# A change to a kernel

A Trainium2 kernel in raw Bass. Each change is traced through the code before it is run; then its result is given, and at the end why.

## The inputs

From the reference program:

~~~python
D_MODEL = 1024
BATCH = 1
SEQ = 512
DEPTH = 1
DEC_BATCH = 8
DEC_SEQ = 8
PAST_LEN = 2048
PAGE_SIZE = 128
D_MIX = D_MODEL
A_HEADS = 4
A_DK = 128
A_DV = 128
A_WIDTH = A_HEADS * A_DV
B_HEADS = 8
B_DH = 64
B_WIDTH = B_HEADS * B_DH
IDX_HEADS = 16
IDX_DIM = 64
TOPK_MAX = 256
ROPE_THETA = 500000.0
B_ROT = B_DH // 4
IDX_ROT = IDX_DIM // 4
HGRN_CHUNK = 64
Q_BLOCK = 128
LN_EPS = 1e-5
ALPHA = (2.0 * DEPTH) ** 0.25
BETA = (8.0 * DEPTH) ** -0.25
IN_WIDTHS = (A_HEADS * A_DK, A_HEADS * A_DK, A_WIDTH, A_WIDTH,
             B_WIDTH, B_WIDTH, B_WIDTH, B_WIDTH,
             IDX_HEADS * IDX_DIM, IDX_DIM, IDX_HEADS)
IN_OFFSETS = tuple(sum(IN_WIDTHS[: i + 1]) for i in range(len(IN_WIDTHS) - 1))
D_IN = sum(IN_WIDTHS)
kernel_name = "hymba_hgrn2_dsa_deepnorm_step"
_drawn_inputs = setup_inputs
def setup_inputs(seed: int = 0) -> dict:
    key = jax.random.key(seed)
    ks = jax.random.split(key, 16)
    n_pages = PAST_LEN // PAGE_SIZE
    n_used = DEC_BATCH * n_pages
    n_pool = (n_used * 5) // 4
    f32 = jnp.float32
    nrm = lambda k, shape, s: s * jax.random.normal(k, shape, f32)
    page_table = jax.random.permutation(ks[0], n_pool)[:n_used].reshape(DEC_BATCH, n_pages).astype(jnp.int32)
    return {
        "x_prompt": nrm(ks[1], (BATCH, SEQ, D_MODEL), 1.0),
        "x_sample": nrm(ks[2], (DEC_BATCH, DEC_SEQ, D_MODEL), 1.0),
        "cache_k": nrm(ks[3], (n_pool, DEPTH, PAGE_SIZE, B_HEADS, B_DH), 1.0),
        "cache_v": nrm(ks[4], (n_pool, DEPTH, PAGE_SIZE, B_HEADS, B_DH), 1.0),
        "cache_kidx": nrm(ks[5], (n_pool, DEPTH, PAGE_SIZE, IDX_DIM), 1.0),
        "state_hgrn": nrm(ks[6], (DEPTH, DEC_BATCH, A_HEADS, A_DK, A_DV), 0.5),
        "page_table": page_table,
        "w_in": nrm(ks[7], (DEPTH, D_MODEL, D_IN), D_MODEL ** -0.5),
        "hgrn_lb_logits": nrm(ks[8], (DEPTH + 1, A_HEADS * A_DK), 0.5),
        "hgrn_norm_g": 1.0 + nrm(ks[9], (DEPTH, A_DV), 0.02),
        "idx_norm_g": 1.0 + nrm(ks[10], (DEPTH, IDX_DIM), 0.02),
        "idx_norm_b": nrm(ks[11], (DEPTH, IDX_DIM), 0.02),
        "w_out": nrm(ks[12], (DEPTH, D_MIX, D_MODEL), BETA * D_MIX ** -0.5),
        "ln_g": 1.0 + nrm(ks[13], (DEPTH, D_MODEL), 0.02),
        "ln_b": nrm(ks[14], (DEPTH, D_MODEL), 0.02),
    }
def setup_inputs(seed=0):
    import zlib
    import numpy as np
    out = dict(_drawn_inputs(seed))
    spreads = {}
    factors = {'cache_k': 3.409,
     'cache_v': 2.709,
     'cache_kidx': 2.885,
     'hgrn_norm_g': 23.886,
     'idx_norm_b': 2.765,
     'ln_g': 7.447,
     'ln_b': 7.844}
    for name, (base, spread) in spreads.items():
        noise = np.random.default_rng([zlib.crc32(name.encode()), seed]).standard_normal(out[name].shape)
        drawn = base * np.exp(spread * noise) if base else spread * noise
        out[name] = __import__('jax').numpy.asarray(drawn.astype(out[name].dtype))
    for name, factor in factors.items():
        out[name] = (out[name] * factor).astype(out[name].dtype)
    return out
~~~

## The kernel

This version passes the check below. Parts that the changes do not touch are left out, as marked.

~~~python
from contextlib import ExitStack
import numpy as np
import concourse.bass as bass
from concourse import mybir
ALU = mybir.AluOpType
ACT = mybir.ActivationFunctionType
F32 = mybir.dt.float32
BF16 = mybir.dt.bfloat16
I32 = mybir.dt.int32
U8 = mybir.dt.uint8
AX = mybir.AxisListType
P = 128
D = 1024
SEQ = 512
NSEQ, NNEW = 8, 8
NS = NSEQ * NNEW
TOK = SEQ + NS
NT = SEQ // P
KC = D // P
HA = 4
HB, DH = 8, 64
HI = 16
PAGE, NPG = 128, 16
PAST = PAGE * NPG
W2 = HB * DH
LS = PAST + NS
TOPK_P, TOPK_S = min(256, SEQ // 4), min(256, (PAST + NNEW) // 4)
G_QA, G_FA, G_IA, G_GA = 0, 512, 1024, 1536
G_QB, G_KB, G_VB, G_GB, G_QI, G_KI = 2048, 2560, 3072, 3584, 4096, 5120
# ... lines 30 to 32 left out
TAKEN = -3.0e38
MASKED = -1.0e30
LEVELS = [0, 1, 2, 4, 8, 16, 32]
CH = 64
# ... lines 37 to 82 left out
    def add(self, ins):
        ins.then_inc(self.sem, 1)
        self.n = self.n + 1
# ... lines 86 to 90 left out
def hybrid_step(nc, x_prompt, x_sample, cache_k, cache_v, cache_kidx, state_hgrn, page_table,
# ... lines 92 to 95 left out
    w_rows = w_in[0].rearrange("(c p) n -> p c n", p=P)
# ... lines 97 to 99 left out
    with ExitStack() as ctx:
# ... lines 101 to 117 left out
        pages = sb("pages", [1, NSEQ * NPG], I32)
# ... lines 119 to 126 left out
        bias_s = sb("bias_s", [NS, LS], BF16)
        small = sb("small", [P, 192])
        gn = sb("gn", [P, P])
        wbuf = sb("wbuf", [P, 2, KC, 512])
# ... lines 131 to 133 left out
        def carve(n):
            a = at[0]
            at[0] += n
            assert at[0] <= ARENA, at[0]
            return arena[:, a:a + n]
        psum = ctx.enter_context(nc.psum_tensor("banks", [P, 8, 512], F32))
# ... lines 140 to 164 left out
        S = carve(LS)[0:NS]
# ... lines 166 to 181 left out
        w_got = sems("w_got", 2)
# ... lines 183 to 190 left out
        tr2, tr2_act, tr2_dve = sem("tr2"), sem("tr2_act"), sem("tr2_dve")
# ... lines 192 to 204 left out
        GROUPS = [(G_KI, 80), (G_QI, 512), (G_QI + 512, 512), (G_VB, 512), (G_KB, 512), (G_QB, 512), (G_GB, 512),
                  (G_IA, 512), (G_GA, 512)]
        WB = (0, 1, 0, 1, 0, 1, 0, 0, 0)
        WCOUNT = (0, 1, 1, 2, 2, 3, 3, 3 + KC, 3 + 2 * KC)
        GB_, IA_, GA_ = 6, 7, 8
# ... lines 210 to 216 left out
        def tiles(g, first, last):
            return [(g, t) for t in range(first, last)]
# ... lines 219 to 222 left out
        FIRST_TILE = {g: [x for x in ORDER if x[0] == g][0] for g in range(1, GB_)}
        LAST_TILE = {g: [x for x in ORDER if x[0] == g][-1] for g in range(1, GB_)}
# ... lines 225 to 236 left out
        ia, ga = aT[:, :, 0:W2], aT[:, :, W2:D]
        probs = [carve(2 * P) for _ in range(2)]
        pT = [carve(2 * P) for _ in range(2)]
# ... lines 240 to 246 stand in the diff
        at[0] = SCORES
        v_buf = [carve(4 * W2).rearrange("p (g n) -> p g n", n=W2) for _ in range(2)]
        masks = carve(W2).bitcast(BF16)
        mark, marks_t, low = (carve(32) for _ in range(3))
        row_sums = [carve(32) for _ in range(2)]
        qst = arena[:, 23040:23040 + 2 * W2]
# ... lines 253 to 260 left out
        nmx, sums, cexp = ([v[:, a:a + 5] for v in seq] for a in (0, 5, 10))
        nmax, total, rtotal = ([v[:, a:a + 1] for v in seq] for a in (15, 16, 17))
        scaled = [v[:, 18:23] for v in seq]
# ... lines 264 to 270 stand in the diff
        sig_ok = sem("sig_ok")
        kg_ok, new_in, masks_got, q_zero = sem("kg_ok"), sem("new_in"), sem("masks_got"), sem("q_zero")
        turned_new, diag_ok, qdiag_ok = sem("turned_new"), sem("diag_ok"), sem("qdiag_ok")
        qk, mx, ex = sem("qk"), sem("mx"), sem("ex")
        p_tr, p_ev, pv = sem("p_tr"), sem("p_ev"), sem("pv")
        nm_ok, c_ok, o_ok = sem("nm_ok"), sem("c_ok"), sem("o_ok")
        qbd_ok, banks_ok = sem("qbd_ok"), sem("banks_ok")
        FB, SB0, PTB, OB, MB = 0, 3, 5, 6, 7
        M_S, M_O, M_P = slice(64, 128), slice(128, 256), slice(256, 384)
        NPAGES = cache_k.shape[0]
        HALF = TOK // 2
        NG = 4 * NSEQ
        FEATURES = [4, 5, 6, 7, 0, 1, 2, 3]
        BY_TOKEN = {g: [(g, t, h) for t in range(NT) for h in range(2)] + [(g, NT, 0)] for g in (GB_, IA_)}
        UNITS = (BY_TOKEN[GB_][2:] + [("f", i, h) for i in FEATURES[:4] for h in range(2)] + BY_TOKEN[IA_]
                 + [("f", i, h) for i in FEATURES[4:] for h in range(2)])
        assert len(UNITS) == NG
        FILLS = ([(GB_, t) for t in range(NT + 1)] + [("f", i, h) for i in FEATURES[:4] for h in range(2)]
                 + [(IA_, t) for t in range(NT + 1)] + [("f", i, h) for i in FEATURES[4:] for h in range(2)]
                 + [(GA_, t) for t in range(NT + 1)])
        FILL_NO = {x: n for n, x in enumerate(FILLS)}
        def q_no(n):
# ... lines 293 to 308 stand in the diff
        at[0] = KEEP2
        xr = [carve(D) for _ in range(2)]
        assert at[0] <= LOADED
        at[0] = LOADED
        fg, pairs, qE = (carve(4 * TOK).rearrange("p (h n) -> p h n", h=HA) for _ in range(3))
# ... lines 314 to 321 left out
        for b in [2 ** i for i in range(3, 8) if 2 ** i <= CH]:
            n = HA * ((TOK if b <= NNEW else SEQ) // b)
# ... lines 324 to 330 left out
        states = [carve(HA * P) for _ in range(2)]
        seqcols = carve(NSEQ * NS)
        apart_v, apart_q = carve(NSEQ * P), [carve(NSEQ * NS) for _ in range(2)]
# ... lines 334 to 404 left out
        def load_x_half(e, h, which):
            w = slice(h * W2, (h + 1) * W2)
            for t in which:
                e.dma_start(xin[0:ROWS[t], t, w], (xp_rows[t] if t < NT else xs_rows)[:, w]
                            ).then_inc(x_half[h] if t == 0 else x_in[t], 16)
        def load_w(e, g):
            c0, w = GROUPS[g]
            e.dma_start(wbuf[:, WB[g], :, 0:w], w_rows[:, :, c0:c0 + w]).then_inc(w_got[WB[g]], 16)
        with nc.Block() as block:
            @block.sync
            def _(sp):
                sp.dma_start(pages[:], page_table.rearrange("s g -> (s g)").rearrange("(a n) -> a n", a=1)).then_inc(pages_in, 16)
# ... lines 417 to 422 left out
                for dst, src in ((sameq, c_sameq), (own, c_own), (pick_f, c_pick), (tri, c_tri)):
                    sp.dma_start(dst[:], src).then_inc(const_in, 16)
                for a in range(2):
                    for h in range(HA):
                        sp.dma_start(lbl[:, a, h:h + 1], hgrn_lb_logits[a, h * P:(h + 1) * P].unsqueeze(1)).then_inc(lb_in, 16)
# ... lines 428 to 435 stand in the diff
                        sp.dma_start(qst[32 * a:32 * a + 32, t * W2:(t + 1) * W2],
# ... lines 437 to 464 stand in the diff
                sp.dma_start(seqcols, c_seqcols).then_inc(par_in, 16)
                sp.wait_ge(o_ok, NSEQ)
# ... lines 467 to 470 left out
                sp.wait_ge(fill, len(FILLS))
# ... lines 472 to 501 left out
            def pe_project(pe, order, then=None):
                for g, t in order:
                    n = SLOT[g, t]
                    w = GROUPS[g][1]
                    if FIRST_TILE[g] == (g, t):
                        pe.wait_ge(w_got[WB[g]], 16 * WCOUNT[g])
# ... lines 508 to 520 left out
            def _(pe):
# ... lines 522 to 612 left out
                def turn_queries(g, t):
# ... lines 614 to 616 left out
                    for job in query_jobs(t):
                        if job >= 2:
                            pe.wait_ge(qi_tr_ev, job - 1)
                        for c in range(4):
                            c0 = (4 * (job % 2) + c) * P
# ... lines 622 to 632 left out
                def turn(x, bank):
                    n = TURN_NO[x]
                    src, t = (k_tok, q_tok)[x[0] == "q"], x[1]
                    pe.wait_ge(roped, ROPED_Q[t] if x[0] == "q" else ROPED_QI + t + 1)
                    pe.wait_ge(tr2_act, min(n, 6))
# ... lines 638 to 655 left out
                def logits(n):
# ... lines 657 to 665 left out
                    page = masks[:, (4 * (s // 4) + g) * P:(4 * (s // 4) + g + 1) * P]
                    pe.matmul(bank, pick4[:, s % 4 * P:(s % 4 + 1) * P], page.unsqueeze(1).to_broadcast([P, 2, P]),
                              start=True, stop=False, skip_group_check=True)
                    pe.wait_ge(kg_ok, 2 * n + 2)
                    for u in range(2):
                        for e in range(2):
                            for j in range(4):
                                d = 4 * j + 2 * u + e
                                mm = pe.matmul(bank[32 * j:32 * j + 32, u * P:(u + 1) * P],
                                               qdiag[s % 2][:, d].rearrange("p b q -> p (b q)"), kg_v[n % 2][:, d],
                                               start=False, stop=(e == 1), skip_group_check=True)
                    mm.then_inc(qk, 1)
                def logits_new(s):
# ... lines 679 to 681 left out
                    pe.matmul(bank, pick[:, s * P:(s + 1) * P], bias_s[:, PAST:LS], start=True, stop=False,
                              skip_group_check=True)
                    for j in range(4):
                        mm = pe.matmul(bank[32 * j:32 * j + 16, :], queries(s, j), kT[:, j, SEQ:TOK],
                                       start=False, stop=(j == 3), skip_group_check=True)
                    mm.then_inc(qk, 1)
# ... lines 688 to 700 stand in the diff
                    for i in range(4):
                        for j in range(4):
                            mm = pe.matmul(psum[32 * j:32 * j + 16, OB, g * P:(g + 1) * P],
                                           pT[n % 2][:, (4 * j + i) * 16:(4 * j + i) * 16 + 16],
                                           v_buf[n % 2][:, i, j * P:(j + 1) * P], start=(i == 0), stop=(i == 3),
                                           skip_group_check=True)
                    mm.then_inc(v_free, 1)
                def turn_probs_new(s):
# ... lines 709 to 715 stand in the diff
                    mm.then_inc(pv, 1)
                def feature_half(i, half, chunks):
                    n, m = FILL_NO["f", i, half], FEATURES.index(i)
                    if chunks[0] == 0:
                        pe.wait_ge(wf_in[m % 2], 16 * (m // 2) + 16)
                        pe.wait_ge(fill_ev, n)
                    for c in chunks:
                        mm = pe.matmul(psum[:, FB, 0:HALF], w_f[m % 2][:, c, :], xT[:, c, half * HALF:(half + 1) * HALF],
                                       start=(c == 0), stop=(c == KC - 1), skip_group_check=True)
                    if chunks[-1] == KC - 1:
                        mm.then_inc(fill, 1)
                def token_tile(g, t, chunks, bank=FB, free=None):
                    n = FILL_NO[g, t]
                    if chunks[0] == 0:
                        pe.wait_ge(w_got[WB[g]], 16 * WCOUNT[g])
                        pe.wait_ge(fill_ev, n if free is None else free)
                    split = 2 if t == NT else 1
                    for c in chunks:
                        for a in range(split):
                            mm = pe.matmul(psum[a * NS:a * NS + ROWS[t], bank, 0:512 // split],
                                           xT[:, c, t * P:t * P + ROWS[t]],
                                           wbuf[:, WB[g], c, a * 512 // split:(a + 1) * 512 // split],
                                           start=(c == 0), stop=(c == KC - 1), skip_group_check=(split == 2))
                    if chunks[-1] == KC - 1:
                        mm.then_inc(fill, 1)
                def unit(n, part):
                    kind, i, h = UNITS[n]
                    if kind == "f":
                        feature_half(i, h, range(4 * part, 4 * part + 4))
                    elif i == NT:
                        token_tile(kind, i, range(4 * part, 4 * part + 4))
                    else:
                        token_tile(kind, i, range(4 * h + 2 * part, 4 * h + 2 * part + 2))
                everything = range(KC)
                pe.wait_ge(proj_ev, max(n for n in range(len(ORDER)) if n % PB == FB) + 1)
                token_tile(GB_, 0, everything)
                pe.wait_ge(prelu, 3 * HI)
                for t in range(NT):
                    turn(("q", t), SB0 + 1 + t)
                pe.wait_ge(proj_ev, len(ORDER))
# ... lines 756 to 777 stand in the diff
                        values(n - 1)
                    if n and n % 4 == 0:
                        values_new(n // 4 - 1)
                token_tile(GA_, 1, everything, 1, 0)
                def level_job(n):
# ... lines 783 to 785 left out
                    if n == 0:
                        pe.wait_ge(fill_ev, FILL_NO[GA_, 1] + 1)
# ... lines 788 to 795 left out
                    for h in range(HA):
                        for a in range(2 if c < NT else 1):
                            c0 = c * P + a * CH
                            mm = pe.matmul(psum[a * CH:(a + 1) * CH, 1 + n % 2, h * CH:(h + 1) * CH], kk[:, h, c0:c0 + CH],
                                           qq[:, h, c0:c0 + CH], start=True, stop=True, skip_group_check=True)
# ... lines 801 to 829 left out
                def turn_back(n, piece, r, width):
                    if n >= 2:
                        pe.wait_ge(turned_ev, n - 1)
                    for c in range(4):
                        src = piece(c)
# ... lines 835 to 1025 left out
            def _(act):
# ... lines 1027 to 1034 left out
                for a in range(2):
                    act.wait_ge(kw, a + 1)
                    nc.scalar.copy(kiwi_f[:, a * HALF:(a + 1) * HALF], psum[0:80, a, 0:HALF]).then_inc(kw_out, 1)
                act.wait_ge(kw, 3)
                nc.scalar.copy(kiwi[:, 0:NT, :], psum[:, TB, 0:NT * 80].rearrange("p (t n) -> p t n", n=80)).then_inc(kw_out, 1)
                nc.scalar.copy(kiwi[0:NS, NT, :], psum[0:NS, TB, NT * 80:(NT + 1) * 80]).then_inc(kw_out, 1)
# ... lines 1041 to 1051 left out
                for s in range(NSEQ):
# ... lines 1053 to 1058 left out
                    if s == 5:
                        act.wait_ge(comb, 4)
                        for k in range(4):
                            scores_in_order(nc.scalar.copy, 0, k).then_inc(s_ok, 1)
# ... lines 1063 to 1065 left out
                for k in range(2):
                    scores_in_order(nc.scalar.copy, 1, k).then_inc(s_ok, 1)
                act.wait_ge(comb_n, 1)
                nc.scalar.copy(S[:, PAST:], psum[0:NS, TB + 1, 0:NS]).then_inc(s_ok, 1)
# ... lines 1070 to 1101 left out
                def load_wf(n):
                    act.dma_start(w_f[n % 2], w_rows[:, :, FEATURES[n] * P:(FEATURES[n] + 1) * P]).then_inc(wf_in[n % 2], 16)
# ... lines 1104 to 1106 left out
                load_wf(0)
                load_wf(1)
                act_evac(act, late_tiles(), turned_and_relu)
                def filled(x, bank=FB):
                    n = FILL_NO[x]
                    act.wait_ge(fill, n + 1)
                    if x[0] == "f":
                        _, i, h = x
                        nc.scalar.copy(aF[:, i, h * HALF:(h + 1) * HALF], psum[:, bank, 0:HALF]).then_inc(fill_ev, 1)
                        return
                    g, t = x
                    dest = {GB_: gB, IA_: ia, GA_: ga}[g]
                    if t < NT:
                        nc.scalar.copy(dest[:, t, :], psum[:, bank, :]).then_inc(fill_ev, 1)
                        return
                    for a in range(2):
                        ins = nc.scalar.copy(dest[0:NS, t, a * 256:(a + 1) * 256], psum[a * NS:a * NS + NS, bank, 0:256])
                        if a == 0:
                            ins.then_inc(act_own, 1)
                    halves_out[0] += 1
                    act.wait_ge(act_own, halves_out[0])
                    ins.then_inc(fill_ev, 1)
# ... lines 1129 to 1135 stand in the diff
                    for b in range(4):
                        r = slice(32 * b, 32 * b + 32)
                        nc.scalar.copy(qdiag[s % 2][r, :, b, :], q32_v[r, s // 4, :, c:c + NNEW]).then_inc(qdiag_ok, 1)
                def exponential(n):
                    s, g = n // 4, n % 4
                    act.wait_ge(mx, q_no(n) + 1)
                    if n >= 2:
                        act.wait_ge(p_tr, q_no(n - 2) + 1)
                    for u in range(2):
                        nc.scalar.activation(probs[n % 2][:, u * P:(u + 1) * P],
# ... lines 1146 to 1157 stand in the diff
                        act.wait_ge(pv, s)
                    nc.scalar.copy(pT_n, psum[:, MB, M_P]).then_inc(p_ev, 1)
                def exponential_new(s):
                    act.wait_ge(mx, 5 * s + 5)
                    if s:
                        act.wait_ge(p_tr, 5 * s)
                    else:
                        act.wait_ge(banks_ok, 4)
                    nc.scalar.activation(probs_n[:, 0:NS], psum[:, MB, M_S], ACT.Exp, bias=nmx[s % 2][:, 4:5],
                                         accum_out=sums[s % 2][:, 4:5]).then_inc(ex, 1)
                    act.wait_ge(nm_ok, s + 1)
                    nc.scalar.activation(cexp[s % 2], nmx[s % 2], ACT.Exp, bias=nmax[s % 2], scale=-1.0).then_inc(c_ok, 1)
                act.wait_ge(pacc, 3 * HI)
                act.wait_ge(stored, STORES)
# ... lines 1172 to 1199 stand in the diff
                nc.scalar.activation(ky, ky, ACT.Sigmoid, scale=-1.0).then_inc(sig_ok, 1)
                filled((GA_, 0), 0)
                nc.scalar.activation(qa, qa, ACT.Silu).then_inc(q_ok, 1)
                nc.scalar.activation(gB[:, 0:NT], gB[:, 0:NT], ACT.Silu).then_inc(gb_ok, 1)
                nc.scalar.activation(gB[0:NS, NT], gB[0:NS, NT], ACT.Silu).then_inc(gb_ok, 1)
                filled((GA_, 1), 1)
# ... lines 1206 to 1214 left out
                def probs_out(a):
                    act.wait_ge(ltr, a + 1)
                    if a >= 2:
                        act.wait_ge(lpv, a - 1)
                    w = (JOB_BLOCK(a) + 1) * P
                    nc.scalar.copy(prT[a % 2][:, 0:w], psum[:, 5 + a % 2, 0:w]).then_inc(ltr_ev, 1)
                def keys_back(t):
                    act.wait_ge(turned, t + 1)
                    nc.scalar.copy(kdT[0:ROWS[t], t, :], psum[0:ROWS[t], t % 2, :]).then_inc(turned_ev, 1)
# ... lines 1224 to 1255 left out
                def deviation(t):
                    if t == NT:
                        act.wait_ge(yb, 2 * NT + 1)
                        act.wait_ge(y_st[t % 2], 16 * (t // 2))
                        nc.scalar.copy(z[t % 2][0:NS, 512:D], psum[NS:2 * NS, YB + (2 * t) % 4, :]).then_inc(y_half, 1)
# ... lines 1261 to 1285 left out
            def _(dve):
# ... lines 1287 to 1309 left out
                nc.vector.tensor_scalar(w_rep.rearrange("p (h q) -> p h q", h=HI),
                                        kiwi[0:NS, NT, DH:DH + HI].unsqueeze(2).to_broadcast([NS, HI, NNEW]),
                                        (HI * DH) ** -0.5, None, ALU.mult).then_inc(wrep_ok, 1)
# ... lines 1313 to 1337 left out
                nc.vector.tensor_tensor(w_all, psum[:, CB, 0:NS], sameq[:], ALU.mult).then_inc(tr_ev, 1)
                dve.wait_ge(tr_ev, 3)
                for s in range(NSEQ):
                    at_s = s % 4 * NNEW
                    nc.vector.tensor_copy(w_seq[:, s, at_s:at_s + NNEW],
                                          w_all[:, s * NNEW:(s + 1) * NNEW]).then_inc(wseq_ok, 1)
# ... lines 1344 to 1359 left out
                me.link(nc.vector.tensor_tensor(S[:, PAST:], S[:, PAST:], own[:, 0, :], ALU.mult))
                nc.vector.tensor_tensor(S[:, PAST:], S[:, PAST:], own[:, 1, :], ALU.add).then_inc(topk, 1)
# ... lines 1362 to 1364 left out
                with dve.Fori(0, TOPK_S // 8) as r:
                    hold(dve, r * 2 + 1)
                    nc.vector.max(best[0:NS, 0, :], S).then_inc(topk, 1)
# ... lines 1368 to 1374 stand in the diff
                    dve.wait_ge(k_in[n % 2], 64 * (n // 2) + 64)
                    if n >= 2:
# ... lines 1377 to 1384 stand in the diff
                    s, g = n // 4, n % 4
                    dve.wait_ge(qk, q_no(n) + 1)
                    if n >= 8:
                        dve.wait_ge(ex, ex_no(n - 8))
# ... lines 1389 to 1395 stand in the diff
                    me.link(nc.vector.scalar_tensor_tensor(dst, second, gather[:, 10:11], dst, ALU.mult, ALU.add))
                def negmax_new(s):
                    dve.wait_ge(qk, 5 * s + 5)
# ... lines 1399 to 1404 left out
                def shares(s):
                    a = s % 2
# ... lines 1407 to 1413 stand in the diff
                    me.link(nc.vector.tensor_tensor_reduce(scaled[a], cexp[a], sums[a], 1.0, 0.0, ALU.mult, ALU.add,
                                                           total[a]))
                    me.link(nc.vector.reciprocal(rtotal[a], total[a]))
                    me.add(nc.vector.tensor_scalar(cexp[a], cexp[a], rtotal[a], None, ALU.mult))
                def gather_out(s):
                    share = cexp[s % 2]
                    me.wait()
                    dve.wait_ge(v_free, 4 * s + 4)
                    dve.wait_ge(pv, s + 1)
                    me.link(nc.vector.tensor_scalar(acc, psum[:, OB, 0:P], share[:, 0:1], None, ALU.mult))
                    for g in (1, 2, 3):
                        me.link(nc.vector.scalar_tensor_tensor(acc, psum[:, OB, g * P:(g + 1) * P], share[:, g:g + 1],
                                                               acc, ALU.mult, ALU.add))
                    nc.vector.scalar_tensor_tensor(osb[:, s, :], psum[:, MB, M_O], share[:, 4:5],
                                                   acc, ALU.mult, ALU.add).then_inc(o_ok, 1)
                def lower_bound():
# ... lines 1430 to 1432 left out
                    me.link(nc.vector.tensor_tensor(lb, lbt[:, 0], lbc, ALU.mult))
                    me.link(nc.vector.tensor_scalar(lbc, lb, -1.0, 1.0, ALU.mult, ALU.add))
# ... lines 1435 to 1437 left out
                def decode_queries():
                    me.link(nc.vector.memset(qbd, 0.0))
                    dve.wait_ge(tr2_act, TURN_NO["q", NT] + 1)
                    for h in range(2):
                        nc.vector.tensor_copy(
                            qbd_v[DH * h:DH * h + DH, :, :, NNEW * h:NNEW * h + NNEW],
                            qT[DH * h:DH * h + DH, :, SEQ:TOK].rearrange("p j (s q) -> p s j q", s=NSEQ)).then_inc(qbd_ok, 1)
# ... lines 1445 to 1453 left out
                def strike(k):
# ... lines 1455 to 1460 left out
                    else:
                        nc.vector.match_replace(SP[b], best[:, b, :], SP[b], TAKEN).then_inc(topk, 1)
                new_queries()
                dve.wait_ge(pacc, 3 * HI)
                for a in range(4):
                    ins = nc.vector.tensor_copy(pick4[:, a * P:(a + 1) * P].rearrange("p (c i q) -> p c i q", c=4, i=4),
                                                ident[:].rearrange("p (i s q) -> p s i q", i=4, s=4)[:, a].unsqueeze(1)
                                                .to_broadcast([P, 4, 4, NNEW]))
# ... lines 1469 to 1478 left out
                for n in range(NG + 1):
                    s, g = n // 4, n % 4
                    more = n < NG
                    if more:
                        turn_keys(n)
# ... lines 1484 to 1494 stand in the diff
                        negmax(n)
                        if g == 3:
                            negmax_new(s)
                        strike(3 * n + 2)
                    if n == NG // 2:
                        lower_bound()
                def prompt_bias():
                    dve.wait_ge(topk, base + 3 * NG)
                    me.add(nc.vector.tensor_copy(bias_p[:, 0:P], tri[:, 2, :]))
                    for b in (1, 2, 3):
                        me.add(nc.vector.tensor_scalar(SP[b], SP[b], 0.9 * TAKEN, MASKED, ALU.is_gt, ALU.mult))
# ... lines 1506 to 1510 left out
                def forget_gate():
                    dve.wait_ge(sig_ok, 1)
                    for h in range(HA):
                        nc.vector.tensor_scalar(fg[:, h], fg[:, h], lbc[:, h:h + 1], lb[:, h:h + 1], ALU.mult, ALU.add).then_inc(f_ok, 1)
                def input_key():
                    dve.wait_ge(sig_ok, 2)
                    for h in range(HA):
                        ins = nc.vector.tensor_scalar(ky[:, h], ky[:, h], lbc[:, h:h + 1], None, ALU.mult)
# ... lines 1519 to 1525 left out
                def first_decay():
                    dve.wait_ge(f_ok, HA)
                    dve.wait_ge(q_ok, 1)
                    nc.vector.tensor_tensor(qE, qa, fg, ALU.mult).then_inc(qe_ok, 1)
                def longer_runs(l):
# ... lines 1531 to 1534 left out
                    nc.vector.tensor_tensor(decay[2 * LEVELS[l]][:, :, 0:n].unsqueeze(3), left, right, ALU.mult).then_inc(run_ok, 1)
                def decay_by(l, c):
# ... lines 1537 to 1543 left out
                    nc.vector.tensor_tensor(queries, queries, left.to_broadcast(list(queries.shape)), ALU.mult).then_inc(qe_ok, 1)
                    nc.vector.tensor_tensor(keys, keys, right.to_broadcast(list(keys.shape)), ALU.mult).then_inc(ke_ok, 1)
                def scores_out(n):
                    l, c = JOBS[n]
                    dve.wait_ge(lv, n + 1)
                    if c < NT:
                        out, mask, src = sc[:, c], levels[:, l], psum[:, 1 + n % 2, 0:HA * CH]
                    else:
                        out = sc_n.rearrange("p (h n) -> p h n", h=HA)
                        mask = levels[0:NS, l].rearrange("p (h n) -> p h n", h=HA)
                        src = psum[0:NS, 1 + n % 2, 0:HA * NS].rearrange("p (h n) -> p h n", h=HA)
                    nc.vector.copy_predicated(out, mask, src).then_inc(lv_ev, 1)
# ... lines 1556 to 1564 left out
                def attended(a):
# ... lines 1566 to 1572 left out
                    nc.vector.scalar_tensor_tensor(g, psum[:, 7, 0:DH], ri4[:, a % 4:a % 4 + 1],
                                                   g, ALU.mult, ALU.mult).then_inc(lout, 1)
# ... lines 1575 to 1593 left out
                def new_state(c):
# ... lines 1595 to 1597 left out
                    for h in range(HA):
                        old, st = (states[(c + a) % 2][:, h * P:(h + 1) * P] for a in (1, 0))
                        src = psum[:, 4 + c % 2, h * P:(h + 1) * P]
                        if c == 0:
                            nc.vector.tensor_copy(st, src).then_inc(st_ok, 1)
                        else:
                            if h == 0:
                                dve.wait_ge(st_ok, HA * c)
                            nc.vector.scalar_tensor_tensor(st, old, decay[CH][:, h, c:c + 1], src,
                                                           ALU.mult, ALU.add).then_inc(st_ok, 1)
# ... lines 1608 to 1626 left out
                def mean_square(t):
                    dve.wait_ge(ss_ok, HA * (t + 1))
                    v = ss[0:ROWS[t], t * HA:(t + 1) * HA]
                    nc.vector.tensor_scalar(v, v, 1.0 / P, EPS, ALU.mult, ALU.add).then_inc(ss_v, 1)
# ... lines 1631 to 1649 left out
                def decode_gate(a):
                    dve.wait_ge(turned_ev, 2 * (NT + 1))
                    dve.wait_ge(os_tr, a + 1)
                    for h in range(2):
                        g = mixB[DH * h:DH * h + DH, :, SEQ + 32 * a:SEQ + 32 * a + 32].rearrange(
                            "p j (s q) -> p j s q", q=NNEW)
                        src = psum[DH * h:DH * h + DH, a, :].rearrange("p (s j x) -> p j s x", s=4, j=4)[
# ... lines 1657 to 1678 left out
                def add_and_norm(t):
# ... lines 1680 to 1684 left out
                    for a in range(2):
# ... lines 1686 to 1696 left out
                        nc.vector.scalar_tensor_tensor(zz[:, w], xr[t % 2][0:r, w], ALPHA, y,
                                                       ALU.mult, ALU.add).then_inc(zr, 1)
# ... lines 1699 to 1708 left out
                    nc.vector.scalar_tensor_tensor(zz, zz, sd[0:r], lnb[0:r], ALU.mult, ALU.add).then_inc(zf, 1)
# ... lines 1710 to 1717 left out
            def _(pool):
# ... lines 1719 to 1721 left out
                pool.dma_start(w_k, w_rows[:, :, G_KI:G_KI + 80]).then_inc(wk_in, 16)
                pool.dma_start(ofseq[:], c_ofseq).then_inc(ofseq_in, 16)
                pool.wait_ge(rows_ok, 1)
                pool.wait_ge(w_got[1], 16)
# ... lines 1726 to 1746 left out
                def store(dst, src):
                    pool.dma_start(dst, src).then_inc(stored, 16)
# ... lines 1749 to 1762 left out
                def weigh(g, t):
                    for m in indexer_jobs(g, t):
                        b, h = m // HI + 1, m % HI
                        src = relu_p[:, m % 4, 0:(b + 1) * P]
                        pool.wait_ge(weighed, m + 1)
                        if h == 0:
                            nc.gpsimd.tensor_copy(SP[b], src).then_inc(pacc, 1)
                        else:
                            pool.wait_ge(pacc, m)
                            nc.gpsimd.tensor_tensor(SP[b], SP[b], src, ALU.add).then_inc(pacc, 1)
                        if h == HI - 1:
                            d = SP[b][:, b * P:]
                            pool.wait_ge(pacc, m + 1)
                            me.link(nc.gpsimd.tensor_tensor(d, d, tri[:, 0, :], ALU.mult))
# ... lines 1777 to 1799 left out
                pool.wait_ge(bias_ok, 1)
                for m in range(NG):
                    if m >= 2:
# ... lines 1803 to 1809 stand in the diff
                pool.wait_ge(par_in, 16)
                pool.wait_ge(qe_ok, len(UPDATES) + 1)
                for h in range(HA):
                    if h == 2:
                        pool.wait_ge(lmax, NA)
                    nc.gpsimd.tensor_tensor(qx[h], seqcols.rearrange("p (s n) -> p s n", s=NSEQ),
                                            qE[:, h, SEQ:TOK].unsqueeze(1).to_broadcast([P, NSEQ, NS]),
                                            ALU.mult).then_inc(qx_ok, 1)
                pool.wait_ge(gn_in, 16)
                pool.wait_ge(gate_ok, 2)
                for t in range(NT + 1):
                    r = ROWS[t]
                    v = ga[0:r, t].rearrange("p (h n) -> p h n", h=HA)
                    nc.gpsimd.tensor_tensor(v, v, gn[0:r].unsqueeze(1).to_broadcast([r, HA, P]), ALU.mult).then_inc(gate_ok, 1)
                def values_apart(h):
                    nc.gpsimd.tensor_tensor(vx[h], ia[0:NS, NT, h * P:(h + 1) * P].unsqueeze(1).to_broadcast([NS, NSEQ, P]),
                                            ofseq[:].unsqueeze(2).to_broadcast([NS, NSEQ, P]), ALU.mult).then_inc(vx_ok, 1)
# ... lines 1827 to 1832 left out
                for h in range(HA):
                    pool.wait_ge(dec_o, h // 2 + 1)
                    nc.gpsimd.tensor_tensor(s0[:, :, h, :], s0[:, :, h, :],
                                            decay[NNEW][:, h, SEQ // NNEW:].unsqueeze(2).to_broadcast([P, NSEQ, P]),
                                            ALU.mult).then_inc(sdec, 1)
# ... lines 1838 to 1859 left out
~~~

## The check

Each version is built for the chip and then run in the instruction-level simulator with its race detector on. The run must end, and the outputs must be finite and agree with the reference within bounds. A version can fail by a data race, a semaphore race, a deadlock, NaN or inf, wrong values, a read of memory that it has not written, or a refusal by the build. The simulator fills memory that was never written with NaN and refuses most reads of bytes that still belong to an earlier tile.

## Change 1, to the kernel above

~~~diff
--- before.py
+++ after.py
@@ -240,7 +240,7 @@
         probs_n, pT_n, acc = carve(P), carve(P), carve(P)
         assert at[0] <= LOADED
         at[0] = LOADED
-        k_buf = [carve(4 * W2) for _ in range(2)]
+        k_buf = [carve(4 * W2).rearrange("p (g n) -> p g n", n=W2) for _ in range(2)]
         w_f = [carve(KC * P).rearrange("p (c n) -> p c n", c=KC) for _ in range(2)]
         q32 = carve(2 * W2)
         assert at[0] <= SCORES
@@ -264,7 +264,7 @@
         qbd_v = qbd.rearrange("p (s j n) -> p s j n", s=NSEQ, j=4)
         spare = wbuf[:, 1].rearrange("p c n -> p (c n)")
         kg = [spare[:, b * 2048:(b + 1) * 2048] for b in range(2)]
-        kg_v = [v.rearrange("p (t e c) -> p e t c", t=4, c=32) for v in kg]
+        kg_v = [v.rearrange("p (i e c) -> p e i c", i=4, c=32) for v in kg]
         k_in, v_in = sems("k_in", 2), sems("v_in", 2)
         v_free = sem("v_free")
         wf_in, fill, fill_ev = sems("wf_in", 2), sem("fill"), sem("fill_ev")
@@ -293,16 +293,13 @@
             return 5 * (n // 4) + n % 4
         def ex_no(n):
             return 9 * (n // 4) + 2 * (n % 4) + 2
-        def value_pages(e, n):
+        def p_no(n):
+            return 65 * (n // 4) + 16 * (n % 4) + 16
+        def page_loads(e, cache, buf, arrived, n):
             for i in range(4):
                 pg = e.value_load(pages[0:1, 4 * n + i:4 * n + i + 1], min_val=0, max_val=NPAGES - 1)
-                e.dma_start(v_buf[n % 2][:, i, :],
-                            cache_v[bass.ds(pg, 1), 0].rearrange("a p h d -> p (a h d)")).then_inc(v_in[n % 2], 16)
-        def key_pages(e, n, which):
-            for i in which:
-                pg = e.value_load(pages[0:1, 4 * n + i:4 * n + i + 1], min_val=0, max_val=NPAGES - 1)
-                e.dma_start(k_buf[n % 2][32 * i:32 * i + 32].rearrange("p (t n) -> p t n", t=4),
-                            cache_k[bass.ds(pg, 1), 0].rearrange("a (t p) h d -> p (a t) (h d)", t=4)).then_inc(k_in[n % 2], 16)
+                e.dma_start(buf[n % 2][:, i, :],
+                            cache[bass.ds(pg, 1), 0].rearrange("a p h d -> p (a h d)")).then_inc(arrived[n % 2], 16)
         def hold(dve, value):
             dve.wait_ge(topk, value)
             nc.vector.memset(small[:, 95:96], 0.0)
@@ -428,8 +425,8 @@
                 sp.dma_start(gn[:], hgrn_norm_g.partition_broadcast(P)).then_inc(gn_in, 16)
                 sp.wait_ge(pages_in, 32)
                 sp.wait_ge(comb, NSEQ)
-                key_pages(sp, 0, range(4))
-                key_pages(sp, 1, range(4))
+                page_loads(sp, cache_k, k_buf, k_in, 0)
+                page_loads(sp, cache_k, k_buf, k_in, 1)
                 sp.wait_ge(roped, ROPED_Q[NT])
                 for t in range(2):
                     for a in range(4):
@@ -437,28 +434,13 @@
                                      q_tok[32 * t:32 * t + 32, NT, :]).then_inc(new_in, 16)
                 sp.wait_ge(bias_ok, 1)
                 for a in range(2):
-                    for i in range(4):
-                        sp.dma_start(masks[32 * i:32 * i + 32, a * W2:(a + 1) * W2].rearrange("p (g n) -> p g n", g=4),
-                                     bias_s[32 * a:32 * a + 32, 0:PAST].rearrange("p (g i n) -> p i g n", g=4, i=4)[:, i]
+                    for b in range(4):
+                        sp.dma_start(masks[32 * b:32 * b + 32, a * W2:(a + 1) * W2].rearrange("p (g n) -> p g n", g=4),
+                                     bias_s[32 * a:32 * a + 32, 0:PAST].rearrange("p (g b n) -> p b g n", g=4, b=4)[:, b]
                                      ).then_inc(masks_got, 16)
-                def weight_pieces(g, pieces):
-                    c0, w = GROUPS[g]
-                    for c in pieces:
-                        sp.dma_start(wbuf[:, WB[g], c, 0:w], w_rows[:, c, c0:c0 + w]).then_inc(w_got[WB[g]], 16)
                 for n in range(2, NG):
                     sp.wait_ge(kg_ok, 2 * (n - 1))
-                    key_pages(sp, n, range(2))
-                    kind, i, h = UNITS[n - 3]
-                    if n > 2 and kind == "f" and h == 1 and FEATURES.index(i) + 2 < len(FEATURES):
-                        m = FEATURES.index(i) + 2
-                        sp.wait_ge(fill, FILL_NO[kind, i, h] + 1)
-                        sp.dma_start(w_f[m % 2], w_rows[:, :, FEATURES[m] * P:(FEATURES[m] + 1) * P]).then_inc(wf_in[m % 2], 16)
-                    if 8 <= n < 16:
-                        sp.wait_ge(fill, FILL_NO[GB_, NT] + 1)
-                        weight_pieces(IA_, [n - 8])
-                    if n >= NG - 7:
-                        sp.wait_ge(fill, FILL_NO[IA_, NT] + 1)
-                        weight_pieces(GA_, [n - NG + 8] if n > NG - 7 else [0, 1])
+                    page_loads(sp, cache_k, k_buf, k_in, n)
                 sp.wait_ge(qk, 5 * NSEQ)
                 sp.dma_start(levels_f, c_levels.rearrange("p (l n) -> p l n", l=NLEV)).then_inc(lev_in, 16)
                 sp.wait_ge(v_free, NG)
@@ -688,13 +670,13 @@
                 def turn_probs(n):
                     pe.wait_ge(ex, ex_no(n))
                     if n:
-                        pe.wait_ge(p_ev, q_no(n - 1) + 1)
+                        pe.wait_ge(p_ev, p_no(n - 1))
                     for u in range(2):
                         mm = pe.transpose(psum[:, PTB, u * P:(u + 1) * P], probs[n % 2][:, u * P:(u + 1) * P], ident[:])
                     mm.then_inc(p_tr, 1)
                 def values(n):
                     s, g = n // 4, n % 4
-                    pe.wait_ge(p_ev, q_no(n) + 1)
+                    pe.wait_ge(p_ev, p_no(n))
                     pe.wait_ge(v_in[n % 2], 64 * (n // 2) + 64)
                     if g == 0 and s:
                         pe.wait_ge(o_ok, s)
@@ -709,7 +691,7 @@
                     pe.wait_ge(ex, 9 * s + 9)
                     pe.transpose(psum[:, MB, M_P], probs_n, ident[:]).then_inc(p_tr, 1)
                 def values_new(s):
-                    pe.wait_ge(p_ev, 5 * s + 5)
+                    pe.wait_ge(p_ev, 65 * s + 65)
                     for j in range(4):
                         mm = pe.matmul(psum[32 * j:32 * j + 16, MB, M_O], pT_n[:, 32 * j:32 * j + 16],
                                        v_tok[:, NT, j * P:(j + 1) * P], start=True, stop=True, skip_group_check=True)
@@ -756,22 +738,24 @@
                 pe.wait_ge(bias_ok, 1)
                 for n in range(NG + 1):
                     last = n == NG
-                    if not last:
+                    if n == 0:
                         unit(n, 0)
                         unit(n, 1)
-                    else:
-                        token_tile(GA_, 0, everything)
+                        pe.wait_ge(qbd_ok, 2)
+                        pe.wait_ge(tr2_act, 8)
                     if n:
                         turn_probs(n - 1)
                     if n and n % 4 == 0:
                         turn_probs_new(n // 4 - 1)
                     if not last:
-                        if n == 0:
-                            pe.wait_ge(qbd_ok, 2)
-                            pe.wait_ge(tr2_act, 8)
                         logits(n)
                         if n % 4 == 3:
                             logits_new(n // 4)
+                    if last:
+                        token_tile(GA_, 0, everything)
+                    elif n:
+                        unit(n, 0)
+                        unit(n, 1)
                     if n == 1:
                         pe.wait_ge(banks_ok, 4)
                     if n:
@@ -1129,7 +1113,7 @@
                 filled((GB_, 0))
                 for t in range(2):
                     turned_out(act, nc.scalar.copy, tr2_act, ("q", t), SB0 + 1 + t)
-                def queries_apart_by_page(s):
+                def queries_apart_by_group(s):
                     c = s % 4 * NNEW
                     if s >= 2:
                         act.wait_ge(qk, 5 * (s - 1))
@@ -1146,12 +1130,15 @@
                                              psum[:, SB0 + n % 2, u * P:(u + 1) * P],
                                              ACT.Exp, bias=tops[s % 2][:, g, u:u + 1],
                                              accum_out=row_sums[s % 2][:, 2 * g + u:2 * g + u + 1]).then_inc(ex, 1)
-                def probs_out(n):
+                def probs_out(n, groups):
                     act.wait_ge(p_tr, q_no(n) + 1)
                     if n >= 2:
                         act.wait_ge(v_free, n - 1)
-                    nc.scalar.copy(pT[n % 2].rearrange("p (c u q) -> p c u q", c=16, u=2),
-                                   psum[:, PTB, 0:2 * P].rearrange("p (u c q) -> p c u q", u=2, q=NNEW)).then_inc(p_ev, 1)
+                    turned_p = psum[:, PTB, 0:2 * P].rearrange("p (u c b q) -> p b c u q", u=2, c=4, b=4)
+                    by_page = pT[n % 2].rearrange("p (c i u q) -> p i c u q", c=4, i=4, u=2)
+                    for i in groups:
+                        for b in range(4):
+                            nc.scalar.copy(by_page[32 * b:32 * b + 32, i], turned_p[32 * i:32 * i + 32, b]).then_inc(p_ev, 1)
                 def probs_new_out(s):
                     act.wait_ge(p_tr, 5 * s + 5)
                     if s:
@@ -1172,28 +1159,40 @@
                 act.wait_ge(tr2, len(TURNS))
                 act.wait_ge(q_zero, 1)
                 act.wait_ge(turned_new, 1)
-                queries_apart_by_page(0)
-                queries_apart_by_page(1)
+                queries_apart_by_group(0)
+                queries_apart_by_group(1)
+                def fill_out(n):
+                    kind, i, h = UNITS[n]
+                    if kind == "f":
+                        filled((kind, i, h))
+                        m = FEATURES.index(i)
+                        if h == 1 and m + 2 < len(FEATURES):
+                            load_wf(m + 2)
+                    elif h == 1 or i == NT:
+                        filled((kind, i))
+                def weight_pieces(g, pieces):
+                    c0, w = GROUPS[g]
+                    for c in pieces:
+                        act.dma_start(wbuf[:, WB[g], c, 0:w], w_rows[:, c, c0:c0 + w]).then_inc(w_got[WB[g]], 16)
+                fill_out(0)
                 for n in range(NG + 1):
                     if n:
-                        exponential(n - 1)
-                    if n and n % 4 == 0:
-                        exponential_new(n // 4 - 1)
+                        probs_out(n - 1, range(2))
                     if n < NG:
-                        kind, i, h = UNITS[n]
-                        if kind == "f":
-                            filled((kind, i, h))
-                        elif h == 1 or i == NT:
-                            filled((kind, i))
+                        exponential(n)
+                    if n % 4 == 3:
+                        exponential_new(n // 4)
                     if n:
-                        probs_out(n - 1)
+                        probs_out(n - 1, range(2, 4))
                     if n and n % 4 == 0:
                         probs_new_out(n // 4 - 1)
+                    if 0 < n < NG:
+                        fill_out(n)
+                    last_tile = [k for k in range(NG) if UNITS[k][0] in (GB_, IA_) and UNITS[k][1] == NT and k <= n][-1:]
+                    for k in last_tile:
+                        weight_pieces(UNITS[k][0] + 1, range(2 * (n - k), min(2 * (n - k) + 2, KC)))
                     if n % 4 == 0 and 4 < n < NG:
-                        queries_apart_by_page(n // 4)
-                    if n + 2 < NG:
-                        act.wait_ge(kg_ok, 2 * (n + 1))
-                        key_pages(act, n + 2, range(2, 4))
+                        queries_apart_by_group(n // 4)
                 act.wait_ge(kg_ok, 2 * NG)
                 nc.scalar.activation(fg, ky, ACT.Sigmoid).then_inc(sig_ok, 1)
                 act.wait_ge(sig_ok, 1)
@@ -1368,7 +1367,11 @@
                     hold(dve, r * 2 + 2)
                     nc.vector.match_replace(S, best[0:NS, 0, :], S, TAKEN).then_inc(topk, 1)
                 dve.wait_ge(topk, 2 * (TOPK_S // 8) + 1)
-                me.add(nc.vector.tensor_scalar(bias_s[:, 0:PAST], S[:, 0:PAST], 0.9 * TAKEN, MASKED, ALU.is_gt, ALU.mult))
+                for g in range(4):
+                    c = slice(g * 512, (g + 1) * 512)
+                    me.add(nc.vector.tensor_scalar(bias_s[:, c].rearrange("p (b i n) -> p i b n", b=4, i=4),
+                                                   S[:, c].rearrange("p (i b n) -> p i b n", b=4, i=4),
+                                                   0.9 * TAKEN, MASKED, ALU.is_gt, ALU.mult))
                 me.link(nc.vector.tensor_scalar(newbias, S[:, PAST:], 0.9 * TAKEN, MASKED, ALU.is_gt, ALU.mult))
                 nc.vector.tensor_tensor(bias_s[:, PAST:], newbias, own[:, 2, :], ALU.add).then_inc(bias_ok, 1)
                 def turn_keys(n):
@@ -1377,8 +1380,8 @@
                         dve.wait_ge(qk, q_no(n - 2) + 1)
                     for a in range(2):
                         w = slice(1024 * a, 1024 * a + 1024)
-                        nc.vector.transpose(kg[n % 2][:, w], k_buf[n % 2][:, w]).then_inc(kg_ok, 1)
-                def over_pages(op, mid, src):
+                        nc.vector.transpose(kg[n % 2][:, w], k_buf[n % 2].rearrange("p g n -> p (g n)")[:, w]).then_inc(kg_ok, 1)
+                def over_rows(op, mid, src):
                     nc_in = src.rearrange("p (i q) -> p q i", i=4).unsqueeze(1).to_broadcast([P, 4, NNEW, 4])
                     me.link(nc.vector.tensor_reduce(mid.rearrange("p (i q) -> p i q", i=4), nc_in, AX.X, op))
                 def negmax(n):
@@ -1389,7 +1392,7 @@
                     me.link(nc.vector.tensor_reduce(mark[:, 0:2], psum[:, SB0 + n % 2, 0:2 * P].rearrange("p (u n) -> p u n", u=2),
                                                     AX.X, ALU.max, negate=True))
                     me.link(nc.vector.transpose(marks_t, mark))
-                    over_pages(ALU.min, low, marks_t)
+                    over_rows(ALU.min, low, marks_t)
                     nc.vector.transpose(tops[s % 2][:, g], low).then_inc(mx, 1)
                 def by_heads(dst, first, second):
                     me.link(nc.vector.tensor_scalar(dst, first, gather[:, 9:10], None, ALU.mult))
@@ -1407,7 +1410,7 @@
                     dve.wait_ge(c_ok, s + 1)
                     dve.wait_ge(ex, 9 * (s + 1))
                     me.link(nc.vector.transpose(marks_t, row_sums[a]))
-                    over_pages(ALU.add, low, marks_t)
+                    over_rows(ALU.add, low, marks_t)
                     me.link(nc.vector.transpose(sums_t, low))
                     of_page = sums_t[:, 0:8].rearrange("p (g u) -> p g u", u=2)
                     by_heads(sums[a][:, 0:4], of_page[:, :, 0], of_page[:, :, 1])
@@ -1484,11 +1487,11 @@
                     if n == 0:
                         decode_queries()
                         rest_of_queries()
-                    if g == 1 and s > 0:
-                        gather_out(s - 1)
                     if more:
                         strike(3 * n)
                         strike(3 * n + 1)
+                    if g == 1 and s > 0:
+                        gather_out(s - 1)
                     if g == 0 and s:
                         shares(s - 1)
                     if more:
@@ -1803,7 +1806,7 @@
                         pool.wait_ge(v_free, m - 1)
                     if m == 1:
                         pool.wait_ge(turned_new, 1)
-                    value_pages(pool, m)
+                    page_loads(pool, cache_v, v_buf, v_in, m)
                 pool.wait_ge(v_free, NG)
                 nc.gpsimd.memset(sc, 0.0).then_inc(sc_z, 1)
                 nc.gpsimd.memset(sc_n, 0.0).then_inc(sc_z, 1)
~~~

### Trace

**Step 1. The hunks in order.**
- `k_buf` becomes a [P, 4, 512] view; `kg_v` goes from (t e c) to (i e c).
- `p_no` is new; `page_loads` replaces `value_pages` and `key_pages` (semaphores `k_in`, `v_in`).
- SP: key pages 0 and 1 through `page_loads`; the mask DMAs use index b; the loop loses the `w_f` and weight DMAs and loads all four key pages.
- PE: the waits on `p_ev` are renumbered; `unit(n)` moves behind `logits(n)` for n > 0; GA_ tile 0 moves behind `turn_probs(31)`.
- ACT: `probs_out` becomes 16 copies in two halves; the loop now runs `exponential(n)` instead of `exponential(n - 1)`; `fill_out` is new; the `w_f` loads (through `load_wf`) and `weight_pieces` move here; the key DMAs go.
- DVE: `bias_s` is written permuted in four ops; `turn_keys` flattens `k_buf`; `over_pages` is renamed; `gather_out` moves behind two strikes.
- Pool: the values come through `page_loads`.

**Step 2. Does the key layout still match the queries?** The load puts token 32b+r of page i at partition 32b+r, columns i*512 to i*512+511. The 32x32 transpose gives `kg[32b+c, i*512+e*32+r]`. `kg_v` "p (i e c) -> p e i c" has 4*16*32 = 2048 columns, so `kg_v[:, d]` is [P, 4, 32], column (i, r). `qdiag[:, d]` has 32 columns (b q). Output row 32j+8b+q, column u*128+32i+r, is the logit for token 32b+r of page i. Consistent.

**Step 3. Do the masks follow?** `bias_s[:, c]` viewed "p (b i n) -> p i b n" takes `S` viewed "(i b n)", with n = 32. The mask DMA takes block b, 128 columns (i n), to partitions 32b..32b+31. `pick4` carries row 32b+8(s%4)+q to output row 32j+8b+q. Column (i, n) matches step 2. The four `me.add` calls precede an `me.link` and the increment of `bias_ok`; the bodies of `me.link` and `me.wait` are left out. The operands have three free dimensions, as `nc_in` has.

**Step 4. Do the probabilities reach `values` in its order?** The transpose leaves partition 32i+r, columns u*128+32j+8b+q. `turned_p[32i:32i+32, b]` is [32, c, u, q]; `by_page[32b:32b+32, i]` has the same shape, at column 64c+16i+8u+q. `values` reads from `(4 * j + i) * 16`, which is 64j+16i. Equal. Both sides start at multiples of 32, on ScalarE, reading PSUM and writing fp32 SBUF.

**Step 5. Counts on `p_ev`.** There are 16 per group and one new, so 65 per sequence. p_no(0)=16, p_no(3)=64, new(0)=65, p_no(4)=81, p_no(31)=519, new(7)=520. ACT finishes `probs_out(3)` before `probs_new_out(0)` in trip 4, so the numbers agree.

**Step 6. Weights moved to ACT.** UNITS has GB_ tiles at 0-6, features at 7-14, IA_ at 15-23 and features at 24-31. `last_tile` gives k=6: pieces 0,1 at n=6 up to 6,7 at n=9, then empty ranges. k=23 gives GA_ at n=23..26. `fill_out(6)` has waited for `fill` before the overwrite. `w_got[0]` reaches 16*11, then 16*19, matching `WCOUNT`. `load_wf(m + 2)` comes after `filled` of the second half, so PE has finished that buffer.

**Step 7. The key loop on SP.** `wait_ge(kg_ok, 2*(n-1))` covers `turn_keys(n-2)`, the last reader of `k_buf[n%2]`. Each load adds 64 to `k_in`, and DVE waits for 64*(n//2)+64. Closed.

**Step 8. ACT loop, first trips.** Trip 0: `exponential(0)` waits for `mx` >= 1. It needs `logits(0)`, whose `qdiag` is written before the loop by `queries_apart_by_group(0)`. Trip 4: `exponential(4)` waits for `mx` >= 6, and sequence 1 was likewise prepared before the loop. Trip 7: `exponential(7)`, then `exponential_new(1)`. All of these can proceed.

**Step 9. ACT loop, trip 8.** Who writes `qdiag` for sequence 2? Only `if n % 4 == 0 and 4 < n < NG: queries_apart_by_group(n // 4)`, the last statement of trip 8. Ahead of it in the same trip stands `exponential(8)`, with `act.wait_ge(mx, q_no(n) + 1)`: q_no(8) = 5*2+0 = 10, so `mx` >= 11.
- `mx` gains five per sequence (four `negmax`, one `negmax_new`, as `exponential_new` waits for 5s+5). Sequences 0 and 1 give 10, so the 11th is `negmax(8)`.
- `negmax(8)` waits `dve.wait_ge(qk, q_no(n) + 1)`, `qk` >= 11. That increment is the last matmul of `logits(8)`.
- `logits(8)` has s=2 and reads `qdiag[0]`, which must hold sequence 2. Its increments are `qdiag_ok`.

**Step 10. Does anything break the chain?** The PE wait on `qdiag_ok` lies in the left-out start of `logits`. Its existence follows from the data: `qdiag_ok` has no other evident consumer, and ACT writes what PE reads in `logits(8)`. In the version before, ACT's trip 8 ran `exponential(7)`, `probs_out(7)` and `probs_new_out(1)` before the queries. These need only `turn_probs(7)` and `turn_probs_new(1)`, which PE issues before `logits(8)`, so the queries could be written. Now ACT, whose queue is strict FIFO by the Trainium skill's TensorE page, stops at `mx` >= 11 with the copies behind it. `mx` cannot reach 11 without `qk` 11, nor `qk` 11 without the copies. The cycle is ACT, PE, DVE, ACT. `queries_apart_by_group(2)` itself waits only for `qk` >= 5, already met, but is never reached.

**Step 11. Remaining places.**
- After the loop, Sigmoid reads `ky`. If `ky` is the G_FA half, it was filled in units 7-14. `qa` is read only after `filled((GA_, 0), 0)`, behind PE's wait on `fill_ev`.
- `gather_out(s-1)` at DVE trip 4s+1 needs `pv` s, from PE trip 4s and ACT trip 4s; no further cycle.
- `levels_f` follows `qk` 40, which no longer implies that unit 31 is done; its location is left out, so nothing is concluded.

**Step 12. Weighing.** The layout, the `p_ev` counts and the weight loads hold. The software pipeline on ACT was moved one group earlier while the query copies kept their place. The wait cycle at n=8 does not depend on timing and is met in the middle of decode attention. Were the hidden PE wait weaker, a race on `qdiag[0]` would result, but the earlier version could hardly have passed so. A deadlock is forecast.

Verdict before the run: it deadlocks (chance of passing: 3 in 100).

### Result

The version deadlocked.

~~~text
DeadlockException: Deadlock detected!
simulate(): machine quiescent with 42 timeline(s) still parked — deadlock:
  core 0 I-3115: parked on SemWait { wait: SyncWait { sync_type: semaphore, id: 185, ant_name: Some("qdiag_ok"), wait_mode: sem_ge_imm, wait_value: Some(12), wait_reg: None }, receive_overhead_ns: 29 }
  core 0 I-6186: parked on SemWait { wait: SyncWait { sync_type: semaphore, id: 187, ant_name: Some("mx"), wait_mode: sem_ge_imm, wait_value: Some(11), wait_reg: None }, receive_overhead_ns: 4 }
  core 0 I-723: parked on SemWait { wait: SyncWait { sync_type: semaphore, id: 179, ant_name: Some("kg_ok"), wait_mode: sem_ge_imm, wait_value: Some(20), wait_reg: None }, receive_overhead_ns: 0 }
[cut]
~~~

## Trying a fix

Steps 9 and 10 found this cycle. PE is parked on `qdiag_ok` 12, four copies for each of three sequences; ACT's `exponential(8)` is parked on `mx` 11; SP's trip 11 on `kg_ok` 20. The query copies must precede the group's exponential.

~~~diff
--- before.py
+++ after.py
@@ -1179,4 +1179,6 @@
                     if n:
                         probs_out(n - 1, range(2))
+                    if n % 4 == 0 and 4 < n < NG:
+                        queries_apart_by_group(n // 4)
                     if n < NG:
                         exponential(n)
@@ -1192,6 +1194,4 @@
                     for k in last_tile:
                         weight_pieces(UNITS[k][0] + 1, range(2 * (n - k), min(2 * (n - k) + 2, KC)))
-                    if n % 4 == 0 and 4 < n < NG:
-                        queries_apart_by_group(n // 4)
                 act.wait_ge(kg_ok, 2 * NG)
                 nc.scalar.activation(fg, ky, ACT.Sigmoid).then_inc(sig_ok, 1)
~~~

At trip 8 the copies wait only for `qk` 5, already reached, so `logits(8)`, `negmax(8)` and `exponential(8)` can follow; trips 12 to 28 repeat this. The `qk` wait still protects the old `qdiag`, and no count changes. The main risk is a fault hidden behind the deadlock, such as the `levels_f` load, which no longer waits for unit 31 and whose location is left out. Chance of passing: 82 in 100.

The patched version passed the check.

The pass confirms that the late query copies were the fault, and on a chip the patched version was not run. The patch cures the fault: it moves one call, adds no wait and gives up no part of the change. PE's `logits(4 * s)` now follows copies made in the same ACT trip; the end of ACT trip 4s - 1 would have served too, since `mx` 5s there already implies the needed `qk`.

## Why change 1 failed

The deciding rule is in the code: a wait cannot be met when the increments it needs stand, by way of other engines, behind it in the same in-order queue. Before the change, trip 4s of ACT ran only exponentials of sequence s - 1, so the copies at its end still came before the first exponential of sequence s. A chip would hang too, since the Trainium skill's page on debugging hangs names unsatisfiable semaphore waits as a cause. Not run.

The trace in hindsight. The forecast of the trace was right. Steps 9 and 10 decided it.

Step 10 has one false phrase. Of the old trip 8 it says that `exponential(7)`, `probs_out(7)` and `probs_new_out(1)` "need only `turn_probs(7)` and `turn_probs_new(1)`". `exponential(7)` needs `mx` >= 9, `probs_out(7)` needs `v_free` >= 6, and the old trip also ran `exponential_new(1)`, which needs `mx` >= 10. None of these needs sequence 2, so the conclusion stands.

Step 10 inferred the PE wait on `qdiag_ok` from left-out lines; the message confirms it. The patched version settles the layout doubts of steps 2 to 4 for this check. It also keeps the `levels_f` order of step 11, which the check accepts; for a chip that is not run.

To carry over. When a pipelined loop on one in-order engine is shifted so that a stage handles item n instead of n - 1, check each producer left later in the same trip: does the stage's wait depend, through other engines, on what that producer writes? Test the first item that the calls before the loop do not cover, here n = 8.
